# A change to a kernel

A Trainium2 kernel in raw Bass. Each change is traced through the code before it is run; then its result is given, and at the end why.

## The inputs

From the reference program:

~~~python
D_MODEL = 1024
BATCH = 1
SEQ = 512
DEPTH = 1
D_MIX = D_MODEL
ATTN_HEAD_DIM = 64
ATTN_HEADS = (D_MIX // 2) // ATTN_HEAD_DIM
ATTN_KV_HEADS = 2
ATTN_WIDTH = ATTN_HEADS * ATTN_HEAD_DIM
ATTN_KV_WIDTH = ATTN_KV_HEADS * ATTN_HEAD_DIM
WINDOW = 128
BLOCK = 128
ROPE_THETA = 10000.0
GLA_HEADS = 4
GLA_WIDTH = D_MIX - ATTN_WIDTH
GLA_DV = GLA_WIDTH // GLA_HEADS
GLA_DK = GLA_DV // 2
GLA_QK_WIDTH = GLA_HEADS * GLA_DK
GLA_GATE_RANK = 16
GLA_GATE_TAU = 16.0
GLA_CHUNK = 64
D_FF = 2816
PLE_DIM = 256
EPS = 1e-6
IN_SIZES = (ATTN_WIDTH, ATTN_KV_WIDTH, ATTN_KV_WIDTH,
            GLA_QK_WIDTH, GLA_QK_WIDTH, GLA_WIDTH, GLA_GATE_RANK, GLA_WIDTH)
D_IN = sum(IN_SIZES)
DEPTH_2 = 2
CHUNK = 64
Q_BLOCK = 128
ROPE_THETA_2 = 500000.0
ROPE_FRACTION = 4
NORM_EPS = 1e-6
N_MIXERS = 2
DIFF_HEAD_DIM = 64
DIFF_HEADS = D_MODEL // (2 * DIFF_HEAD_DIM)
DIFF_V_DIM = 2 * DIFF_HEAD_DIM
DSA_HEAD_DIM = 64
DSA_HEADS = D_MODEL // DSA_HEAD_DIM
DSA_Q_RANK = D_MODEL // 4
def setup_inputs(seed=0):
    out = dict(first_inputs(seed))
    for name, value in second_inputs(seed + 1).items():
        if name != "x":
            out[name + "_2"] = value
    return out
def setup_inputs(seed=0):
    import zlib
    import numpy as np
    out = dict(_drawn_inputs(seed))
    spreads = {}
    factors = {'q_norm': 7.131,
     'k_norm': 6.378,
     'attn_sinks': 7.237,
     'gla_b_gate': 2.745,
     'ple_gate_norm': 4.716,
     'norm_mix_2': 2.681,
     'norm_mlp_2': 2.733,
     'diff_q_norm_2': 5.074,
     'diff_k_norm_2': 5.011,
     'diff_lam_k1_2': 6.801,
     'diff_subln_2': 4.07,
     'dsa_cq_norm_2': 7.723,
     'dsa_q_norm_2': 8.0,
     'dsa_k_norm_2': 8.0}
    for name, (base, spread) in spreads.items():
        noise = np.random.default_rng([zlib.crc32(name.encode()), seed]).standard_normal(out[name].shape)
        drawn = base * np.exp(spread * noise) if base else spread * noise
        out[name] = __import__('jax').numpy.asarray(drawn.astype(out[name].dtype))
    for name, factor in factors.items():
        out[name] = (out[name] * factor).astype(out[name].dtype)
    return out
~~~

## The kernel

This version passes the check below. Parts that the changes do not touch are left out, as marked.

~~~python
from contextlib import ExitStack
import math
import numpy as np
import concourse.bass as bass
from concourse import mybir
F32 = mybir.dt.float32
F32R = mybir.dt.float32r
BF16 = mybir.dt.bfloat16
I32 = mybir.dt.int32
U8 = mybir.dt.uint8
ALU = mybir.AluOpType
ACT = mybir.ActivationFunctionType
AX = mybir.AxisListType
P = 128
D = 1024
S = 512
KT = D // P
NT = S // P
BC = 256
EPS = 1e-6
BIG = 1e30
HD = 64
# ... lines 23 to 31 left out
PAIR_UNITS = [(g, n) for g in range(KT) for n in (3, 2, 1, 0)]
MASK_UNITS = [(g, n) for n in range(1, NT) for g in range(KT)]
# ... lines 34 to 100 left out
    at, n = {}, 0
# ... lines 102 to 119 left out
def program(nc, io, out):
    at = plan()
    NB = at["end"]
    ctx = ExitStack()
    with ctx:
# ... lines 125 to 147 left out
        xg2_hi, xg2_lo, h2_hi, h2_lo, free_x2, free_h2 = h_hi, h_lo, xg_hi, xg_lo, free_h, free_x
# ... lines 149 to 156 left out
        buf_d = sb("buf_d", [P, 2, S])
# ... lines 158 to 161 left out
        rs_sq = sb("rs_sq", [P, P])
# ... lines 163 to 187 left out
        eps_rest = sm[:, 78:79]
        sm0 = sb("sm0", [P, 6, 8])
        psum = ctx.enter_context(nc.psum_tensor("psum", [P, 8, S], F32))
        bank = [psum[:, i, :] for i in range(8)]
        TILES = {"gq": 5, "gla": 4, "dq": 8, "dk": 8, "sua": 4, "sub": 4, "cq": 2, "kx": 1, "sk": 8, "sq": 8}
        def use(name, kind, v=0):
            if name in ("a2", "a3"):
                per = {"_oc": KT, "_hi": 0}.get(kind, KT * NT)
                return sem("pairs" + kind), v + (per if name == "a3" else 0)
            users = {"_hi": ("gla", "sua", "sub", "cq"), "_rot": ("gq",), "_sin": ("gq",), "_cos": ("gq",),
                     "_out": ("gq", "gla", "sua", "sub", "cq")}.get(kind, tuple(TILES))
            each = {"_rms": lambda n: 1, "_rs": lambda n: 1, "_sq": lambda n: (TILES[n] + 1) // 2,
                    "_msq": lambda n: (TILES[n] + 1) // 2}.get(kind, TILES.get)
            return sem("norm" + kind), v + sum(each(n) for n in users[:users.index(name)])
# ... lines 202 to 211 left out
        def load(e, c, j, src, nk=KT, cols=BC):
            if c >= 2 or not isinstance(j, int):
                e.wait_ge(sem("lo_done"), 2 * j + (c - 1))
            dst = w_raw[:, c % 2, :].rearrange("p (k f) -> p k f", f=BC)[:, 0:nk, 0:cols]
            e.dma_start(dst, src).then_inc(sem(f"landed{c % 2}"), 16)
# ... lines 217 to 235 left out
        def hi_first(e, c, h):
            e.wait_ge(sem(f"landed{c}") if h else sem(f"first{c}"), 16)
            cols = slice(h * KT * BC // 2, (h + 1) * KT * BC // 2)
            ins = e.activation(w_hi[:, c, cols], w_raw[:, c, cols], ACT.Copy)
            ins.then_inc(sem("hi_done") if h else sem("hi_first"), 1)
        def lo_first(e, c, h):
            e.wait_ge(sem("hi_done") if h else sem("hi_first"), c + 1)
            cols = slice(h * KT * BC // 2, (h + 1) * KT * BC // 2)
            ins = e.tensor_tensor(w_lo[:, c, cols], w_raw[:, c, cols], w_hi[:, c, cols].bitcast(F32), ALU.subtract)
            ins.then_inc(sem("lo_done") if h else sem("lo_first"), 1)
        def hi_part(e, c, q):
# ... lines 247 to 250 left out
            ins = e.activation(w_hi[:, c % 2, cols], w_raw[:, c % 2, cols], ACT.Copy)
            ins.then_inc(sem("hi_done") if q == 3 else sem("hi_part"), 1)
        def lo_part(e, c, q):
            if q == 3:
                e.wait_ge(sem("hi_done"), c + 1)
            else:
                e.wait_ge(sem("hi_part"), q + 1)
            cols = slice(q * 2 * BC, (q + 1) * 2 * BC)
            ins = e.tensor_tensor(w_lo[:, c % 2, cols], w_raw[:, c % 2, cols], w_hi[:, c % 2, cols].bitcast(F32),
                                  ALU.subtract)
            if q == 3:
                ins.then_inc(sem("lo_done"), 1)
# ... lines 263 to 291 left out
        cq_hi, cq_lo = h2_lo[:, 0:2, :], h2_lo[:, 2:4, :]
# ... lines 293 to 295 left out
        p0 = [b[:, :, :] for b in (buf_c, buf_d)]
# ... lines 297 to 307 left out
        gkx, qx1, qx2, qx3 = buf_d[:, :, :], free_h[:, 4:6, :], free_h[:, 6:8, 256:512], free_h[:, 6:8, 0:128]
# ... lines 309 to 329 left out
        GN = {
# ... lines 331 to 343 left out
            "sua": dict(tiles=[(q2[:, t, :], t, t, gcol[:, 3:4]) for t in range(4)], sel=1,
                        pairs=[q2[:, 2 * i:2 * i + 2, :] for i in range(2)]),
            "sub": dict(tiles=[(q2[:, 4 + t, :], 4 + t, t, gcol[:, 3:4]) for t in range(4)], sel=1,
                        pairs=[q2[:, 4 + 2 * i:6 + 2 * i, :] for i in range(2)]),
            "cq": dict(tiles=[(cq[:, t, :], t, 0, gains[:, G_CQ + t:G_CQ + t + 1]) for t in range(2)], sel=2, pairs=[cq]),
        }
        def squares(name, i):
            if name == "sq":
                return GN[name]["pairs"][i]
            return {"sua": (buf_a, buf_b), "sub": (buf_c, sq)}.get(name, (sq,) * 4)[i]
        def stat_rows(name):
# ... lines 355 to 362 stand in the diff
            return (h_hi, h_lo) if p < 4 else (h2_hi, h2_lo)
        def ngain(p, t):
            g = NORM_GAIN[p] + t
            return gains[:, g:g + 1]
        block = ctx.enter_context(nc.Block())
        @block.sync
        def _(sp):
            def load_first(c, h, w):
                k0 = h * KT // 2
                dst = w_raw[:, c, :].rearrange("p (k f) -> p k f", f=BC)[:, k0:k0 + KT // 2, :]
                sp.dma_start(dst, rows(w, k0, KT // 2)[:, :, 0:BC]).then_inc(sem(f"landed{c}") if h else sem(f"first{c}"), 16)
# ... lines 374 to 392 left out
            def ffn(name, groups, wg, wu, wd, skip=0, between=None):
                f0 = 0
                for g, tiles in enumerate(groups):
# ... lines 396 to 412 left out
                    if between and g == 0:
                        between()
# ... lines 415 to 436 left out
            sp.dma_start(arena[0:1, 1024:1536].bitcast(I32), io["positions_2"]).then_inc(sem("p_in"), 16)
# ... lines 438 to 444 left out
            def gather(r, name, z, i):
                if name == "sq":
                    sp.wait_ge(*((sem("up_copied"), 7) if i == 0 else (sem("evac"), at["dsa"] + 8)))
                else:
                    sp.wait_ge(*use(name, "_nrm", 4 * i + 4))
# ... lines 450 to 492 left out
            sp.wait_ge(*use("kx", "_nrm", 1))
# ... lines 494 to 528 left out
        def _(pe):
# ... lines 530 to 535 left out
            def begin(c, j=0):
                wait_lo(pe, c, j)
                if c >= 2 or not isinstance(j, int):
                    pe.wait_ge(sem("evac"), 2 * j + (c - 1))
# ... lines 540 to 553 left out
            def tok_part(c, m, width, per_bank, after=None, a=(xg_hi, xg_lo), mid=None, two_done=None):
                for t in range(NT):
                    dst = two(c, m + t // per_bank)[:, (t % per_bank) * width:(t % per_bank + 1) * width]
                    ts = slice(t * P, (t + 1) * P)
                    for k in range(KT):
                        last = mm3(dst, (a[0][:, k, ts], a[1][:, k, ts]), wtile(c, k, m, width), k == 0, k == KT - 1)
# ... lines 560 to 567 left out
            def tok_blk(c, after=None, a=(xg_hi, xg_lo), mid=None, two_done=None):
                begin(c)
# ... lines 570 to 580 left out
            def ffn(name, groups, p, gated, between=None, before_down=None, last_down=None):
                for g, tiles in enumerate(groups):
# ... lines 583 to 598 left out
                    if last_down and g == len(groups) - 1:
                        last_down(c, waits)
                        continue
# ... lines 602 to 604 left out
                    if between and g < 2:
                        between(g)
            def gn_stat(name, i):
                d = GN[name]
                pe.wait_ge(*((sem("q_sq"), i + 1) if name == "sq" else use(name, "_sq", i + 1)))
                if i == 0 and use(name, "_rms")[1]:
                    pe.wait_ge(*use(name, "_rms"))
                for j in range(d["pairs"][i].shape[1]):
                    idx = d["tiles"][2 * i + j][2]
                    undivided = name in ("sua", "sub")
                    first, final = 2 * i + j == 0, 2 * i + j == len(d["tiles"]) - 1 and not undivided
                    for n in range(NT):
                        last = mm(stat_rows(name)[32 * n:32 * n + 32, :], sel[:, d["sel"], 14 - 2 * idx:46 - 2 * idx],
                                  squares(name, i)[:, j, n * P:(n + 1) * P], first, final)
                if undivided and i == 1:
                    half = ("sua", "sub").index(name)
                    pe.wait_ge(sem("eps_s0"), 4 * half + 4)
                    for n in range(NT):
                        last = mm(stat_rows(name)[32 * n:32 * n + 8, :],
                                  eps_s0[:, half, NT - 1 - n, :], ident[:], False, True)
                last.then_inc(use(name, "_msq")[0], 1)
            def rotate(i):
                pe.wait_ge(*use("gq", "_nrm", i + 1))
# ... lines 628 to 630 left out
            def gn_step(name, i, rope=False):
                idx = GN[name]["tiles"][i][2]
                if i == 0:
                    pe.wait_ge(*use(name, "_rs", 1))
                    if name in SHARED:
                        pe.wait_ge(sem("rs_shared"), SHARED.index(name) + 1)
# ... lines 637 to 645 stand in the diff
            def rope_turn(r):
                pe.wait_ge(*packed(r))
                if r:
                    pe.wait_ge(sem("rope_sin"), r)
                mm(bank[5], rot[:], buf_a[:, r % 2, :]).then_inc(sem("rope_rot"), 1)
            def first_blocks():
# ... lines 652 to 655 left out
                for k0 in (0, 4):
                    for i in range(2):
                        if k0 == 0:
                            pe.wait_ge(sem("lo_first"), i + 1)
                        else:
                            begin(c + i)
# ... lines 662 to 679 left out
            ffn("ffn1", GROUPS1, 0, True, between=setup)
# ... lines 681 to 685 left out
            gn_stat("gq", 0)
            begin(c + 2)
# ... lines 688 to 690 left out
            gn_stat("gq", 1)
            blk(c + 3, ms=(0,))
            gn_stat("gq", 2)
# ... lines 694 to 700 left out
            tok_blk(c + 6, after=lambda t: gn_step("gq", t, rope=True))
            tok_blk(c + 7, after=lambda t: gn_step("gq", 4, rope=True) if t == 0 else rotate(4) if t == 1 else None)
            blk(c + 8)
            def a1_scores(u):
# ... lines 705 to 707 left out
                for half in range(2):
                    dst = bank[a1_bank(u) + half]
                    if u % 2 == 0:
                        mm(dst, ident_bf[:], first_mask, True, False)
                    else:
                        mm(dst.rearrange("p (b k) -> p b k", b=2), ident_bf[:],
# ... lines 714 to 906 left out
            def pairs_attention(name, dsa, early=False):
                units = MASK_UNITS if dsa else PAIR_UNITS
                def score_bank(u, cc):
                    return bank[2 * ((u + 1) % 2) + cc]
                def scores(u):
                    g, n = units[u]
                    w = (n + 1) * P
                    if u >= 2:
                        pe.wait_ge(*use(name, "_exp", u - 1))
# ... lines 916 to 929 left out
                    for cc in range(2):
                        dst = score_bank(u, cc)
                        if dsa:
                            last = mm(dst[:, 0:w], ident_bf[:], kmask[:, n - 1, 0:w], False, True)
                        else:
                            last = mm(dst[:, n * P:w], ident_bf[:], chunk_mask, False, True)
                    last.then_inc(use(name, "_s")[0], 1)
                def transposes(u):
                    g, n = units[u]
                    pe.wait_ge(*use(name, "_exp" if dsa else "_prob", u + 1))
                    if dsa:
                        if u >= 1:
                            pe.wait_ge(*use(name, "_ptc", u))
# ... lines 943 to 948 left out
                    else:
                        if u >= 2:
                            pe.wait_ge(*use(name, "_ptc", u - 1))
                        if u == 1:
                            pe.wait_ge(sem("rope_sin"), 4)
                        for J in range(n + 1):
                            last = pe.transpose(bank[4 + u % 2][:, J * P:(J + 1) * P],
                                                free_x2[:, 6 + u % 2, J * P:(J + 1) * P], ident[:])
                    last.then_inc(use(name, "_t")[0], 1)
                def values(u):
                    g, n = units[u]
                    pe.wait_ge(*use(name, "_ptc", u + 1))
# ... lines 961 to 964 left out
                    elif u % NT == 0 and u >= 2 * NT:
                        pe.wait_ge(*use(name, "_oc", u // NT - 1))
                    for J in range(n + 1):
                        for cc in range(2 if dsa else 1):
                            if dsa:
                                dst = bank[6][HD * cc:HD * cc + HD, u % NT * P:(u % NT + 1) * P]
                                v = v2[:, J, (2 * g + cc) * HD:(2 * g + cc + 1) * HD]
                            else:
                                dst, v = bank[6 + g % 2][:, n * P:(n + 1) * P], v2[:, J, g * P:(g + 1) * P]
                            row = 8 + 2 * (u % 2) + cc if dsa else 8 + u % 4
                            last = mm(dst, v, free_x2[:, row, J * P:(J + 1) * P], J == 0, J == n)
# ... lines 976 to 993 left out
                for u in range(len(units)):
                    if u + 2 < len(units):
                        scores(u + 2)
                    if not dsa and u == 21:
                        pe.wait_ge(*use(name, "_ptc", u - 1))
                        gn_stat("sua", 0)
                        gn_stat("sua", 1)
                    transposes(u)
                    if dsa and u % NT == 3:
                        spread_sums(u // NT)
# ... lines 1004 to 1009 stand in the diff
                if t == 2:
                    pe.wait_ge(sem("evac"), c + 11)
                    pairs_attention("a2", False, early=True)
            tok_blk(c + 11, mid=lambda t: rope_turn(3) if t == 3 else None, a=xg(4), after=first_pair,
                    two_done=sem("v_two"))
            pairs_attention("a2", False)
            def wout2_half(i, ks):
                w = at["wout2"] + i
                for k in ks:
# ... lines 1019 to 1042 stand in the diff
                last = wout2_half(0, (k,))
                if k == 4:
                    gn_step("sub", 3)
            last.then_inc(sem("pe_blk"), 1)
            wout2_half(1, range(4, KT)).then_inc(sem("pe_blk"), 1)
            wout("wout2", 5, {}, first=2)
            ffn("mlp0", GROUPS2, 5, False)
# ... lines 1050 to 1062 left out
            def up(c, n_tiles, width, after=None):
                begin(c)
# ... lines 1065 to 1080 left out
            def in_k1(k):
                if k == 1:
                    widx_rows()
                if k == 2:
                    gn_step("kx", 0)
                if k == 3:
                    rope_turn(PACK["qi"])
                if k == 5:
                    gn_stat("sk", 0)
                if k == 6:
                    rope_turn(PACK["kx"])
            def in_k2(k):
# ... lines 1093 to 1096 left out
                if k == 4:
                    gn_stat("sk", 1)
                if k >= 6:
                    dots(2, (2 * k - 12, 2 * k - 11))
            def in_k3(k):
# ... lines 1102 to 1105 left out
                if k == 6:
                    gn_stat("sk", 2)
            def in_uq(t):
                if t == 2:
                    gn_stat("sk", 3)
            def first_scores(h):
                pe.wait_ge(*turned_back(PACK["sk"] + h))
                if h == 0:
                    pe.wait_ge(*use("sk", "_nrm", 8))
# ... lines 1115 to 1126 left out
            def first_transposes(h):
                pe.wait_ge(sem("n0_prob"), h + 1)
                for g in range(4):
                    for cc in range(2):
                        part = slice(g * P, (g + 1) * P)
                        last = pe.transpose(bank0(h)[:, cc, part], p0[h][:, cc, part], ident[:])
                last.then_inc(sem("n0_t"), 1)
            def first_values(h):
                pe.wait_ge(sem("n0_ptc"), h + 1)
                pe.wait_ge(sem("evac"), c + 10 + 2 * h)
                for g in range(4):
                    for cc in range(2):
                        head, part = 2 * (4 * h + g) + cc, slice(g * P, (g + 1) * P)
# ... lines 1140 to 1142 left out
            def in_v(b, i):
# ... lines 1144 to 1153 left out
                if j == 10:
                    pe.wait_ge(*use("sq", "_rms", 1))
                    pe.transpose(bank[4][:, P:2 * P], rs_sq[:], ident[:]).then_inc(sem("rs_t"), 1)
# ... lines 1157 to 1180 left out
            def last_blocks(c, waits):
# ... lines 1182 to 1186 left out
                for dst, m, cols in last_outs:
                    for k in range(KT):
                        last = mm3(dst, wtile(c + 3, k, m), (a[0][:, k, cols], a[1][:, k, cols]), k == 0, k == KT - 1)
# ... lines 1190 to 1192 left out
        def _(act):
# ... lines 1194 to 1207 left out
            def ffn(name, groups, p, gated, p_next, between=None, before_down=None):
                stats(p)
                for g, tiles in enumerate(groups):
                    c, h0, s0 = at[name, g, "up"], hcount[0], scount[0]
                    hcount[0] += tiles // 2
                    def gated_pair(j, first=False):
# ... lines 1214 to 1220 left out
                        a(hidden(p)[0][:, bass.ds(2 * j, 2), :], buf_d[:], ACT.Copy).then_inc(sem("h_hi_done"), 1)
                        hi(act, c + 3, j)
                    def square_pair(j, first=False):
                        if first:
                            hi(act, c + 2, j)
                        for s_ in range(2):
                            act.wait_ge(sem("hmul"), 2 * j + (h0 + s_ + 1))
                            a(hidden(p)[0][:, bass.ds(4 * j + 2 * s_, 2), :], buf_d[:], ACT.Copy).then_inc(sem("h_hi_done"), 1)
# ... lines 1229 to 1246 left out
                    if between and g < 2:
                        between(g)
            def sqrt_table():
                a(sm[:, 70:71], eps[:], ACT.Sqrt)
            def gn_square(name, i):
                src = GN[name]["pairs"][i]
                if name not in ("sua", "sub") and use(name, "_msq", i)[1]:
                    act.wait_ge(*use(name, "_msq", i))
                a(squares(name, i)[:, 0:src.shape[1], :], src, ACT.Square).then_inc(use(name, "_sq")[0], 1)
            def gn_rms(name):
                act.wait_ge(*use(name, "_msq", len(GN[name]["pairs"])))
                if use(name, "_rs")[1]:
                    act.wait_ge(*use(name, "_rs"))
                if name in ("sua", "sub"):
                    ins = a(rs_sq[:], stat_rows(name), ACT.Sqrt, bias=eps_rest)
                else:
                    ins = a(rs_sq[:], stat_rows(name), ACT.Sqrt, bias=eps[:])
                ins.then_inc(use(name, "_rms")[0], 1)
            def gn_spread_hi(name):
                act.wait_ge(sem("rs_rounded"), SHARED.index(name) + 1)
# ... lines 1267 to 1274 stand in the diff
                act.wait_ge(sem("angles"), k + 1)
                a(sin_t[:], sin_t[:], ACT.Sin)
                a(cos_t[:], cos_t[:], ACT.Sin).then_inc(sem("tables"), 1)
            def setup(g):
                if g == 0:
                    return
# ... lines 1281 to 1294 left out
            ffn("ffn1", GROUPS1, 0, True, 1, between=setup)
# ... lines 1296 to 1312 left out
            for i in range(9):
# ... lines 1314 to 1317 left out
                if i == 4:
                    act.wait_ge(sem("gate_mm"), 2)
                    gn_rms("gq")
# ... lines 1321 to 1377 left out
            def wout(name, p):
                c = at[name]
                for i in range(4):
                    if name in ("wout1", "wout2") and i == 0:
# ... lines 1382 to 1385 left out
                    if name not in ("wout1", "wout2") or i:
# ... lines 1387 to 1412 left out
            ffn("ffn2", GROUPS1, 2, True, 3, between=embed, before_down=embed_down)
# ... lines 1414 to 1424 left out
            for i in range(11):
# ... lines 1426 to 1429 left out
                if i in (3, 7):
                    gn_rms("dk" if i == 7 else "dq")
# ... lines 1432 to 1437 left out
            def pairs_attention(name, dsa):
                units = MASK_UNITS if dsa else PAIR_UNITS
                def exp(u):
                    w, so = (units[u][1] + 1) * P, 8 * (u % (4 if dsa else 8))
# ... lines 1442 to 1444 left out
                    for cc in range(2):
                        g, n = units[u]
                        row = probs3(u, cc, n) if dsa else free_h2[:, 8 + cc, 0:w] if u == 0 else free_x2[:, 2 * (u % 3) + cc, 0:w]
# ... lines 1448 to 1452 left out
                    last.then_inc(use(name, "_exp")[0], 1)
                def ptc(u):
                    w = (units[u][1] + 1) * P
                    act.wait_ge(*use(name, "_t", u + 1))
                    if u >= (2 if dsa else 4):
                        act.wait_ge(*use(name, "_pv", u - 1 if dsa else u - 3))
# ... lines 1459 to 1464 stand in the diff
                    if dsa:
                        act.wait_ge(sem("a3_raw"), g + 1)
                        n, g0 = 1 + g // 2, 4 * (g % 2)
                        a(h2_hi[:, g0:g0 + 4, n * P:(n + 1) * P], buf_c[:, g % 2, :].rearrange("p (a q) -> p a q", q=P),
                          ACT.Copy).then_inc(use(name, "_hi")[0], 1)
# ... lines 1470 to 1477 stand in the diff
                exp(0)
                if dsa:
                    v_copies(c + 11, 3 * BC, (2, 3))
                else:
                    v_last()
                exp(1)
                for u, (g, n) in enumerate(units):
                    if dsa:
                        ptc(u)
                    if u + 2 < len(units):
# ... lines 1488 to 1492 left out
                    if dsa and u % NT == 3:
                        act.wait_ge(sem("a3_spread"), u // NT + 1)
                        a(buf_d[:, u // NT % 2, :], bank[7], ACT.Copy).then_inc(sem("a3_rows"), 1)
                    if dsa and u == 0:
                        first_out(1)
                    if not dsa and u in (1, 3, 5, 7):
# ... lines 1499 to 1512 stand in the diff
            ffn("mlp0", GROUPS2, 5, False, 6)
            c = at["dsa"]
            stats(6)
            def relus(n, heads=range(8)):
                for hh in heads:
                    u, w = 8 * (n - 1) + hh, (n + 1) * P
# ... lines 1519 to 1522 left out
            def up_copies(b, n, dst, done=0, between=None):
                for t in range(n):
# ... lines 1525 to 1528 left out
                    a(dst[:, t, :], pair_bank(b, t), ACT.Copy).then_inc(sem("up_copied") if t < n - 1 else sem("evac"), 1)
                    if between:
                        between(t)
# ... lines 1532 to 1540 left out
            gn_rms("cq")
            hi(act, c + 3)
            gn_split("cq", cq_hi)
# ... lines 1544 to 1546 left out
            up_copies(c + 3, 4, qi, between=lambda t: gn_rms("kx") if t == 2 else None)
# ... lines 1548 to 1558 left out
            def uq_tile(t):
# ... lines 1560 to 1563 left out
                ins = a(sq_sq[:, t, :], pair_bank(c + 7, t), ACT.Square)
                if t % 2:
                    ins.then_inc(sem("q_sq"), 1)
                ins = a(q2[:, t, :], pair_bank(c + 7, t), ACT.Copy, scale=gcol[:, 2:3])
                ins.then_inc(sem("up_copied") if t < KT - 1 else sem("evac"), 1)
            for t in range(KT):
# ... lines 1570 to 1578 left out
                if t == 4:
                    gn_rms("sk")
            def first_exp(h):
                act.wait_ge(sem("n0_m"), h + 1)
                for cc in range(2):
                    for g in range(4):
                        i, part = 4 * cc + g, slice(g * P, (g + 1) * P)
                        head = 2 * (4 * h + g) + cc
                        last = a(p0[h][:, cc, part], bank0(h)[:, cc, part], ACT.Exp, scale=rs_q[:, 0, head:head + 1],
# ... lines 1588 to 1613 left out
        def _(dve):
            chain = [0]
            def link(ins):
                chain[0] += 1
                ins.then_inc(sem("dve_chain"), 1)
                dve.wait_ge(sem("dve_chain"), chain[0])
            def tt(o, x, y, op):
                return dve.tensor_tensor(o, x, y, op)
            def stt(o, x, s_, y, op0, op1):
                return dve.scalar_tensor_tensor(out=o, in0=x, scalar=s_, in1=y, op0=op0, op1=op1)
            def ts(o, x, s1, s2, op0, op1=None):
                if op1 is None:
                    return dve.tensor_scalar(o, x, s1, None, op0)
                return dve.tensor_scalar(o, x, s1, s2, op0, op1)
# ... lines 1628 to 1631 left out
            def stats(p):
                dve.wait_ge(sem("rms"), p + 1)
                link(dve.reciprocal(rstd[:], rstd[:]))
                if p in (1, 4, 6):
                    link(dve.reciprocal(rstd_tok[:], rstd_tok[:]))
            def evac_scaled(c, dst, j=0, ms=(0, 1)):
                dve.wait_ge(sem("pe_blk"), 2 * j + (c + 1))
                for m in ms:
                    last = tt(dst[:, m, :], two(c, m), rstd[:], ALU.mult)
                last.then_inc(sem("evac"), 1)
            def evac_tok(c, dst, f0):
                dve.wait_ge(sem("pe_blk"), c + 1)
                for t in range(NT):
                    last = ts(dst[:, t, f0:f0 + BC], two(c, t // 2)[:, (t % 2) * BC:(t % 2 + 1) * BC],
                              rstd_tok[:, t:t + 1], None, ALU.mult)
                last.then_inc(sem("evac"), 1)
            def residual(c, i, scale, p_next):
# ... lines 1649 to 1651 left out
                for m in range(2):
                    t = 2 * i + m
                    last = stt(x_res[:, t, :], two(c + i, m), scale, x_res[:, t, :], ALU.mult, ALU.add)
                last.then_inc(sem("evac"), 1)
                split_first = c + i in (at["wout1"], at["wout2"])
# ... lines 1657 to 1664 left out
            def ffn(name, groups, p, gated, scale, p_next, between=None, before_down=None, in_down=None):
                hid_hi, hid_lo = hidden(p)
                stats(p)
                for g, tiles in enumerate(groups):
                    c, h0, s0 = at[name, g, "up"], hcount[0], scount[0]
                    hcount[0] += tiles // 2
                    def gated_pair(j, first=False):
# ... lines 1672 to 1676 left out
                        tt(buf_d[:], buf_b[:], buf_c[:], ALU.mult).then_inc(sem("hmul"), 1)
                        dve.wait_ge(sem("h_hi_done"), j + (h0 + 1))
                        tt(hid_lo[:, bass.ds(2 * j, 2), :], buf_d[:], hid_hi[:, bass.ds(2 * j, 2), :].bitcast(F32),
                           ALU.subtract).then_inc(sem("h_done"), 1)
                        lo(dve, c + 3, j)
                    def square_pair(j, first=False):
                        if first:
                            lo(dve, c + 2, j)
                        for s_ in range(2):
                            evac_scaled(c + s_, buf_b, j)
                            dve.wait_ge(sem("evac"), 2 * j + (c + s_ + 1))
                            stt(buf_d[:], buf_b[:], 0.0, buf_b[:], ALU.max, ALU.mult).then_inc(sem("hmul"), 1)
                            dve.wait_ge(sem("h_hi_done"), 2 * j + (h0 + s_ + 1))
                            ht = bass.ds(4 * j + 2 * s_, 2)
                            tt(hid_lo[:, ht, :], buf_d[:], hid_hi[:, ht, :].bitcast(F32),
# ... lines 1692 to 1705 left out
                        residual(c, i, scale, p_next if g == len(groups) - 1 else None)
                        if in_down:
                            in_down(g, i)
                    if between and g < 2:
                        between(g)
            def rs_clear():
# ... lines 1712 to 1718 stand in the diff
                    dve.wait_ge(sem("rs_rounded"), SHARED.index(name) + 1)
                else:
                    link(ins)
                link(tt(rs_part[:, 1, :], rs_sq[:], rs_part[:, 0, :].bitcast(F32), ALU.subtract))
                for n in range(NT):
                    for part in ((1,) if name in SHARED else range(2)):
# ... lines 1725 to 1738 stand in the diff
                tt(buf_b[:, i % 2, :], bank[4 + i % 2], sin_t[:], ALU.mult).then_inc(use("gq", "_sin")[0], 1)
                dve.wait_ge(*use("gq", "_sin", i + 1))
                dve.wait_ge(*use("gq", "_cos", i + 1))
                tt(o, buf_b[:, i % 2, :], buf_c[:, i % 2, :], ALU.add).then_inc(use("gq", "_out")[0], 1)
            def gq_rope(part):
                tiles = GN["gq"]["tiles"]
                for i in part:
# ... lines 1746 to 1750 left out
            def rope_sin(r):
# ... lines 1752 to 1754 left out
                tt(buf_b[:, r % 2, :], bank[5], sin_t[:], ALU.mult).then_inc(sem("rope_sin"), 1)
            def rope_add(r):
                dve.wait_ge(sem("rope_sin"), r + 1)
                dve.wait_ge(sem("rope_cos"), r + 1)
                tt(buf_b[:, r % 2, :], buf_b[:, r % 2, :], buf_a[:, r % 2, :], ALU.add).then_inc(sem("rope_sum"), 1)
# ... lines 1760 to 1762 left out
            def gn_split(name, dhi, dlo, rsqrt=True):
                if rsqrt:
                    gn_rsqrt(name)
                tiles = GN[name]["tiles"]
                gn_scale(name, 0)
                for i, (z, o, idx, g) in enumerate(tiles):
                    if i >= 3 and i + 1 < len(tiles):
                        dve.wait_ge(*use(name, "_out", i - 2))
                    if i + 1 < len(tiles):
                        gn_scale(name, i + 1)
                    dve.wait_ge(*use(name, "_hi", i + 1))
                    tt(dlo[:, o, :], scaled(name, i), dhi[:, o, :].bitcast(F32), ALU.subtract).then_inc(use(name, "_out")[0], 1)
# ... lines 1775 to 1778 left out
            def angles(k):
                dve.wait_ge(sem("pos_mm"), k + 1)
                ang, turns, r = buf_a[:, 0, :], buf_a[:, 1, :], buf_b[:, 0, :]
                link(ts(ang, bank[7], 1024.0, inv[:, k:k + 1], ALU.mult, ALU.mult))
                link(ts(turns, ang, 1 / TWO_PI, ROUND, ALU.mult, ALU.add))
                link(ts(turns, turns, -ROUND, None, ALU.add))
                left, src = TWO_PI, ang
                for _ in range(3):
                    part = few_bits(left)
                    link(stt(r, turns, -part, src, ALU.mult, ALU.add))
                    left, src = left - part, r
                link(stt(r, turns, -left, r, ALU.mult, ALU.add))
                link(ts(sin_t[:], r, 3.1415925, -3.1415925, ALU.min, ALU.max))
                link(stt(cos_t[:], sin_t[:], -1.0, sin_t[:], ALU.mult, ALU.max))
                ts(cos_t[:], cos_t[:], -1.0, math.pi / 2, ALU.mult, ALU.add).then_inc(sem("angles"), 1)
            def setup(g):
                if g == 1:
                    dve.wait_ge(sem("lam_exp"), 1)
                    link(ts(no_sinks, bank[6][:, 8:16], -1024.0, None, ALU.mult))
                    link(tt(gcol[:, 4:5], sm[:, 75:76], sm[:, 74:75], ALU.subtract))
                    link(ts(gcol[:, 4:5], gcol[:, 4:5], -LAM_INIT, None, ALU.add))
# ... lines 1800 to 1806 left out
                link(dve.tensor_copy(mask_bf[:], arena[:, 0:5 * P]))
                tt(sm[:, 64:65], gains[:, G_LQ:G_LQ + 1], gains[:, G_LK:G_LK + 1], ALU.mult)
                ts(sm[0:8, 66:74], ident[0:8, 0:8], gains[0:8, G_SINK:G_SINK + 1], None, ALU.mult).then_inc(sem("lam_prod"), 1)
# ... lines 1810 to 1838 left out
            tt(glr, two(c + 3, 0)[0:16, :], rstd[0:16, :], ALU.mult).then_inc(sem("evac"), 1)
# ... lines 1840 to 1850 left out
            stt(buf_c[:], buf_a[:], -1.0, buf_a[:], ALU.mult, ALU.max).then_inc(sem("gate_abs"), 1)
# ... lines 1852 to 1866 left out
            def gla_args(l):
# ... lines 1868 to 1870 left out
                tt(odd(ql[l], l), b[:, :, 1, :], ref, ALU.subtract).then_inc(sem("gla_d"), 1)
            def gla_keys(l):
                dve.wait_ge(sem("gla_e"), (2, 4, 5, 8, 9, 10, 11)[FORMED.index(l)])
                ke = blocks(flat(kl[l]), l)[:, :, 0, :]
                tt(ke, ke, blocks(flat(gk), l)[:, :, 0, :], ALU.mult).then_inc(sem("gla_k"), 1)
# ... lines 1876 to 1904 left out
            tt(gkx, gkx, gk, ALU.mult).then_inc(sem("gla_kx"), 1)
            def a1_max(h):
# ... lines 1907 to 1914 left out
                tt(sm[:, so + 12:so + 16].rearrange("p (a b) -> p a b", b=2), low, sink, ALU.subtract).then_inc(sem("a1_m"), 1)
            def a1_norm(h):
# ... lines 1917 to 1921 left out
                tt(pv, pv, sm[:, so + 8:so + 12].unsqueeze(2).to_broadcast([P, 4, 2 * P]), ALU.mult).then_inc(sem("a1_prob"), 1)
            def a1_lo(t):
                dve.wait_ge(sem("a1_hi"), t + 1)
                tt(h_lo[:, t, :], bank[6 + t % 2], h_hi[:, t, :].bitcast(F32), ALU.subtract).then_inc(sem("a1_out"), 1)
# ... lines 1926 to 1976 left out
            for h in range(4):
# ... lines 1978 to 1980 left out
                stt(gla_o[:, h, :], bank[4 + h], gains[:, G_GLA:G_GLA + 1], gog[:, h, :], ALU.mult, ALU.mult).then_inc(sem("gla_oc"), 1)
# ... lines 1982 to 1987 left out
            def embed(g):
                if g == 0:
                    lo(dve, at["proj"] + 2)
                    dve.wait_ge(sem("p_in"), 32)
                    dve.tensor_copy(pos_row, arena[0:1, 1024:1536].bitcast(I32)).then_inc(sem("pos_f32"), 1)
# ... lines 1993 to 2007 left out
            for i in range(4):
# ... lines 2009 to 2012 left out
                for t in (2 * i, 2 * i + 1):
                    tt(x_res[:, t, :], x_res[:, t, :], emb[:, t, :], ALU.add).then_inc(sem("ple_x"), 1)
# ... lines 2015 to 2046 left out
            def v_first(turn):
                dve.wait_ge(sem("v_two"), turn)
                for t in (0, 1):
                    last = ts(v2[:, t, 3 * BC:4 * BC], two(c + 11, 0)[:, t * BC:(t + 1) * BC], rstd_tok[:, t:t + 1], None, ALU.mult)
                last.then_inc(sem("v_rows"), 1)
            def pairs_attention(name, dsa, between=None, early=False):
                units = MASK_UNITS if dsa else PAIR_UNITS
                def smax(u):
                    g, n = units[u]
                    w, so, b = (n + 1) * P, 8 * (u % (4 if dsa else 8)), 2 * ((u + 1) % 2)
                    dve.wait_ge(*use(name, "_s", u + 1))
                    ins = dve.tensor_reduce(sm[:, so:so + 2], psum[:, b:b + 2, 0:w], AX.X, ALU.max, negate=True)
                    if dsa:
                        link(ins)
                        ins = tt(sm[:, so:so + 2], sm[:, so:so + 2], rs_q[:, n, 2 * g:2 * g + 2], ALU.mult)
                    ins.then_inc(use(name, "_m")[0], 1)
                def norm(u):
                    w, so = (units[u][1] + 1) * P, 8 * (u % 8)
                    dve.wait_ge(*use(name, "_exp", u + 1))
                    link(dve.reciprocal(sm[:, so + 5:so + 6], sm[:, so + 3:so + 4]))
                    link(stt(sm[:, so + 4:so + 5], sm[:, so + 2:so + 3], gcol[:, 4:5], sm[:, so + 5:so + 6], ALU.mult, ALU.mult))
                    p0, p1 = (free_x2[:, 2 * (u % 3) + cc, 0:w] if u else free_h2[:, 8 + cc, 0:w] for cc in range(2))
                    d = free_x2[:, 6 + u % 2, 0:w]
                    if u >= 2:
                        dve.wait_ge(*use(name, "_t", u - 1))
                    stt(d, p1, sm[:, so + 4:so + 5], p0, ALU.mult, ALU.add).then_inc(use(name, "_prob")[0], 1)
                    if u % NT == NT - 1:
                        g = u // NT
                        s0 = sm[:, 32 * (g % 2):32 * (g % 2) + 32].rearrange("p (j e) -> p j e", e=8)[:, :, 2:3].to_broadcast([P, NT, 2])
                        stt(eps_s0[:, g // 4, :, 2 * (g % 4):2 * (g % 4) + 2], s0, eps[:], s0, ALU.mult, ALU.mult).then_inc(sem("eps_s0"), 1)
                def recips(q):
                    dve.wait_ge(*use(name, "_exp", NT * q + 4))
                    dve.reciprocal(recip3[:, q % 2, :], sums3[:, q % 2, :]).then_inc(sem("a3_recip"), 1)
                def divide(q):
                    dve.wait_ge(*use(name, "_pv", NT * q + 4))
                    dve.wait_ge(sem("a3_rows"), q + 1)
                    if q >= 2:
                        dve.wait_ge(*use(name, "_oc", q - 1))
                    tt(buf_c[:, q % 2, :], bank[6], buf_d[:, q % 2, :], ALU.mult).then_inc(sem("a3_raw"), 1)
                def out_tile(g):
                    dve.wait_ge(*use(name, "_hi", g + 1))
                    n, g0 = 1 + g // 2, 4 * (g % 2)
                    part = slice(n * P, (n + 1) * P)
                    tt(h2_lo[:, g0:g0 + 4, part], buf_c[:, g % 2, :].rearrange("p (a q) -> p a q", q=P),
                       h2_hi[:, g0:g0 + 4, part].bitcast(F32), ALU.subtract).then_inc(use(name, "_oc")[0], 1)
# ... lines 2092 to 2098 left out
                for u, (g, n) in enumerate(units):
# ... lines 2100 to 2103 left out
                    if u + 2 < len(units):
# ... lines 2105 to 2107 left out
                    if between:
                        between(u)
                    if dsa and u % NT == 1 and u > NT:
                        out_tile(u // NT - 1)
                if dsa:
                    divide(len(units) // NT - 1)
                    out_tile(len(units) // NT - 1)
            v_first(1)
# ... lines 2116 to 2123 stand in the diff
            ffn("mlp0", GROUPS2, 5, False, 1.0, 6)
            c = at["dsa"]
            stats(6)
            rs_clear()
            def halves(n, v):
                return v.rearrange("p (a k) -> p a k", a=2) if n == 3 else v
            def score_row(n):
                row = index_score[n]
                return (row, row[:, 1, P:2 * P]) if n == 3 else (row[:, 0:(n + 1) * P], row[:, n * P:(n + 1) * P])
            def index_sum(n, between=None):
                w = (n + 1) * P
                sc, last = score_row(n)
                for hh in range(8):
                    u = 8 * (n - 1) + hh
                    dve.wait_ge(sem("dot_relu"), u + 1)
                    if hh == 0:
                        ts(sc, halves(n, buf_c[:, u % 2, 0:w]), widx[:, n, 0:1], None, ALU.mult).then_inc(sem("dot_acc"), 1)
                    else:
                        dve.wait_ge(sem("dot_acc"), u)
                        stt(sc, halves(n, buf_c[:, u % 2, 0:w]), widx[:, n, hh:hh + 1], sc, ALU.mult, ALU.add).then_inc(sem("dot_acc"), 1)
                    if between:
                        between(hh)
                dve.wait_ge(sem("dot_acc"), 8 * n)
                link(tt(last, last, chunk_mask, ALU.add))
# ... lines 2148 to 2157 left out
            def mask(n):
                ts(halves(n, kmask[:, n - 1, 0:(n + 1) * P]), score_row(n)[0], -2e38, -BIG, ALU.is_gt,
# ... lines 2160 to 2162 left out
            gn_rsqrt("cq")
            evac_scaled(c + 1, k2[:, 0:2, :])
            lo(dve, c + 3)
            gn_split("cq", cq_hi, cq_lo, rsqrt=False)
            evac_scaled(c + 2, kw.unsqueeze(1), ms=(0,))
            lo(dve, c + 4)
            gn_rsqrt("kx")
# ... lines 2170 to 2185 left out
            index_sum(2, between=in_sum2)
# ... lines 2187 to 2191 left out
            index_sum(3, between=in_sum3)
# ... lines 2193 to 2195 left out
            link(dve.tensor_copy(w_hi[:, (c + 8) % 2, KT * BC // 2:KT * BC], w_raw[:, (c + 8) % 2, KT * BC // 2:KT * BC]))
            take(1, 4)
            lo(dve, c + 8)
            gn_rsqrt("sk")
# ... lines 2200 to 2219 left out
            dve.reciprocal(rs_q[:], bank[4][:, P:2 * P].rearrange("p (n r) -> p n r", r=32)[:, :, 0:16]).then_inc(sem("rs_q"), 1)
            take(2, 2)
            def first_max(h):
# ... lines 2223 to 2229 left out
                tt(m, m, rs, ALU.mult).then_inc(sem("n0_m"), 1)
            def first_norm(h):
# ... lines 2232 to 2234 left out
                tt(heads8(p0[h]), heads8(p0[h]), r.unsqueeze(2).to_broadcast([P, 8, P]), ALU.mult).then_inc(sem("n0_prob"), 1)
            def first_lo(h):
                dve.wait_ge(sem("n0_hi"), h + 1)
                tt(h2_lo[:, 4 * h:4 * h + 4, 0:P], bank[6 + h].rearrange("p (a q) -> p a q", q=P),
                   h2_hi[:, 4 * h:4 * h + 4, 0:P].bitcast(F32), ALU.subtract).then_inc(sem("n0_oc"), 1)
# ... lines 2240 to 2267 left out
            for i, (src, m, cols) in enumerate(last_outs):
                dve.wait_ge(sem("out_mm"), i + 1)
                tt(x_res[:, KT - 2 + m, cols], src, x_res[:, KT - 2 + m, cols], ALU.add).then_inc(sem("out_sum"), 1)
        @block.gpsimd
        def _(pool):
            def add_squares(ready, done, r0, d0, dst):
                for t in range(1, KT):
                    pool.wait_ge(sem(ready), r0 + t + 1)
                    if t == 1:
                        ins = pool.tensor_tensor(dst, sq[:, 0, :], sq[:, 1, :], ALU.add)
                    else:
                        pool.wait_ge(sem(done), d0 + t - 1)
                        ins = pool.tensor_tensor(dst, dst, sq[:, t % 2, :], ALU.add)
                    ins.then_inc(sem(done), 1)
            def fin(p):
                add_squares("sq_done", "ssq_done", 8 * p, 7 * p, ssq[:])
            def gq_cos():
                for i in range(5):
                    pool.wait_ge(*use("gq", "_nrm", i + 1))
# ... lines 2287 to 2323 left out
            def lo_parts(c):
# ... lines 2325 to 2327 left out
                for q in range(4):
                    part = slice(q * S, (q + 1) * S)
# ... lines 2330 to 2357 left out
~~~

## The check

Each version is built for the chip and then run in the instruction-level simulator with its race detector on. The run must end, and the outputs must be finite and agree with the reference within bounds. A version can fail by a data race, a semaphore race, a deadlock, NaN or inf, wrong values, a read of memory that it has not written, or a refusal by the build. The simulator fills memory that was never written with NaN and refuses most reads of bytes that still belong to an earlier tile.

## Change 1, to the kernel above

~~~diff
--- before.py
+++ after.py
@@ -355,8 +355,11 @@
             return bank[5][:, 3 * P:4 * P] if name == "sua" else bank[4][:, 0:P]
         def scaled(name, i):
             return (buf_a, buf_b)[0 if name == "gq" else i // 2 % 2][:, i % 2, :]
-        def spread_bank(i):
-            return bank[6 + i % 2]
+        def spread_bank(name, i):
+            if name == "sua":
+                return bank[(0, 1, 5, 6)[i]]
+            return bank[7 - i % 2] if name == "sub" else bank[6 + i % 2]
+        sua_stat = free_x2[:, 8 + 21 % 4, 3 * P:4 * P]
         def xg(p):
             return (xg_hi, xg_lo) if p < 4 else (xg2_hi, xg2_lo)
         def hidden(p):
@@ -637,9 +640,9 @@
                 if (name, i) == ("sk", 0):
                     pe.wait_ge(sem("dot_relu"), 24)
                 before = use(name, "_nrm", i - 1)
-                if before[1] > 0:
+                if before[1] > 0 and name != "sua":
                     pe.wait_ge(*before)
-                dst = spread_bank(i)
+                dst = spread_bank(name, i)
                 mm(dst, spread[:, idx * P:(idx + 1) * P], rs_hi[:]).then_inc(use(name, "_bc")[0], 1)
                 if rope and i >= 1:
                     rotate(i - 1)
@@ -1004,6 +1007,10 @@
                     lag = 1 if dsa else 2
                     if u >= lag:
                         values(u - lag)
+                if not dsa:
+                    pe.wait_ge(*use(name, "_exp", len(units)))
+                    gn_step("sua", 0)
+                    gn_step("sua", 1)
                 for u in range(len(units) - lag, len(units)):
                     values(u)
             def first_pair(t):
@@ -1019,24 +1026,23 @@
                     for m in range(2):
                         last = mm3(two(w, m), wtile(w, k, m), (h2_hi[:, k, :], h2_lo[:, k, :]), k == 0, k == KT - 1)
                 return last
+            gn_step("sua", 2)
+            pe.wait_ge(*use("a2", "_oc", 7))
+            gn_step("sua", 3)
             gn_stat("sub", 0)
-            pe.wait_ge(*use("a2", "_oc", 7))
-            gn_step("sua", 0)
-            gn_stat("sub", 1)
-            gn_step("sua", 1)
-            gn_step("sua", 2)
             begin(at["wout2"])
             for k in range(4):
                 pe.wait_ge(*use("sua", "_out", k + 1))
                 wout2_half(0, (k,))
                 if k == 0:
-                    gn_step("sua", 3)
-            begin(at["wout2"] + 1)
-            wout2_half(1, (0, 1))
-            gn_step("sub", 0)
-            wout2_half(1, (2,))
+                    begin(at["wout2"] + 1)
+                    pe.wait_ge(*use("sua", "_nrm", 2))
+                wout2_half(1, (k,))
+                if k == 0:
+                    gn_stat("sub", 1)
+                if k == 2:
+                    gn_step("sub", 0)
             gn_step("sub", 1)
-            wout2_half(1, (3,))
             gn_step("sub", 2)
             for k in range(4, KT):
                 pe.wait_ge(*use("sub", "_out", k - 3))
@@ -1267,8 +1273,10 @@
                 for n in range(NT):
                     last = a(rs_hi[0:16, n * P:(n + 1) * P], rs_part[32 * n:32 * n + 16, 0, :], ACT.Copy)
                 last.then_inc(sem("rs_shared"), 1)
-            def gn_split(name, dst):
+            def gn_split(name, dst, part=range(8)):
                 for i, (z, o, idx, g) in enumerate(GN[name]["tiles"]):
+                    if i not in part:
+                        continue
                     act.wait_ge(*use(name, "_nrm", i + 1))
                     a(dst[:, o, :], scaled(name, i), ACT.Copy).then_inc(use(name, "_hi")[0], 1)
             def tables(k):
@@ -1459,6 +1467,7 @@
                     if dsa:
                         last = a(free_x2[:, 8 + 2 * (u % 2):10 + 2 * (u % 2), 0:w], psum[:, 4:6, 0:w], ACT.Copy)
                     else:
+                        w = S if u == 21 else w
                         last = a(free_x2[:, 8 + u % 4, 0:w], bank[4 + u % 2][:, 0:w], ACT.Copy)
                     last.then_inc(use(name, "_ptc")[0], 1)
                 def out_tile(g):
@@ -1470,8 +1479,6 @@
                     else:
                         act.wait_ge(*use(name, "_pv", 4 * (g + 1)))
                         a(q2[:, g, :], bank[6 + g % 2], ACT.Copy).then_inc(use(name, "_oc")[0], 1)
-                        if g == KT - 1:
-                            gn_spread_hi("sua")
                         if g % 2:
                             act.wait_ge(*use(name, "_oc", g + 1))
                             gn_square(("sua", "sub")[g // 4], g // 2 % 2)
@@ -1499,14 +1506,15 @@
                         hi_part(act, at["diff"] + 13, u // 2)
                     if dsa and 4 <= u < 8:
                         hi_part(act, at["dsa"] + 13, u - 4)
-                    if not dsa and u == 30:
-                        sqrt_table()
+                    if not dsa and u == 28:
+                        gn_spread_hi("sua")
                 if not dsa:
-                    gn_rms("sua")
+                    gn_split("sua", h2_hi, (0,))
                 out_tile(len(units) // NT - 1)
             pairs_attention("a2", False)
+            gn_split("sua", h2_hi, (1, 2, 3))
+            sqrt_table()
             gn_rms("sub")
-            gn_split("sua", h2_hi)
             gn_spread_hi("sub")
             gn_split("sub", h2_hi)
             wout("wout2", 5)
@@ -1712,7 +1720,8 @@
                 link(dve.memset(rs_hi[:].bitcast(F32), 0.0))
             def gn_rsqrt(name):
                 dve.wait_ge(*use(name, "_rms", 1))
-                link(dve.reciprocal(rs_sq[:], rs_sq[:]))
+                if name != "sua":
+                    link(dve.reciprocal(rs_sq[:], rs_sq[:]))
                 ins = dve.tensor_copy(rs_part[:, 0, :], rs_sq[:])
                 if name in SHARED:
                     ins.then_inc(sem("rs_rounded"), 1)
@@ -1725,14 +1734,23 @@
                         last = dve.tensor_copy(rs_hi[32 * part:32 * part + 16, n * P:(n + 1) * P],
                                                rs_part[32 * n:32 * n + 16, part, :])
                 last.then_inc(use(name, "_rs")[0], 1)
+            def sua_seed():
+                dve.wait_ge(*use("a2", "_ptc", 22))
+                ins = ts(rs_sq[:].bitcast(I32), sua_stat.bitcast(I32), -0.5, 1597463007.0, ALU.mult, ALU.add)
+                link(ins)
+            def sua_newton():
+                t = buf_d[:, 1, 0:P]
+                link(tt(t, rs_sq[:], rs_sq[:], ALU.mult))
+                link(stt(t, t, -0.5, sua_stat, ALU.mult, ALU.mult))
+                link(stt(rs_sq[:], t, 1.5, rs_sq[:], ALU.add, ALU.mult))
             def gn_scale(name, i):
                 z, o, idx, g = GN[name]["tiles"][i]
                 dve.wait_ge(*use(name, "_bc", i + 1))
                 o = scaled(name, i) if isinstance(o, int) else o
                 if g is None:
-                    ins = tt(o, spread_bank(i), z, ALU.mult)
+                    ins = tt(o, spread_bank(name, i), z, ALU.mult)
                 else:
-                    ins = stt(o, spread_bank(i), g, z, ALU.mult, ALU.mult)
+                    ins = stt(o, spread_bank(name, i), g, z, ALU.mult, ALU.mult)
                 ins.then_inc(use(name, "_nrm")[0], 1)
             def gq_out(i, o):
                 dve.wait_ge(*use("gq", "_rot", i + 1))
@@ -2116,8 +2134,18 @@
             pairs_attention("a2", False, early=True)
             rope_sin(3)
             dve.wait_ge(sem("pe_blk"), c + 12)
-            pairs_attention("a2", False, between=lambda u: lo_part(dve, c + 13, u // 2 - 1) if u in (3, 5, 7, 9) else None)
-            gn_split("sua", h2_hi, h2_lo)
+            def in_a2(u):
+                if u in (3, 5, 7, 9):
+                    lo_part(dve, c + 13, u // 2 - 1)
+                if u == 23:
+                    sua_seed()
+                if u in (24, 25, 26):
+                    sua_newton()
+                if u == 27:
+                    dve.sem_inc(use("sua", "_rms")[0], 1)
+                    gn_rsqrt("sua")
+            pairs_attention("a2", False, between=in_a2)
+            gn_split("sua", h2_hi, h2_lo, rsqrt=False)
             gn_split("sub", h2_hi, h2_lo)
             for i in range(4):
                 residual(at["wout2"], i, 1.0, 5)
~~~

### Trace

1. The hunks, in order.
   - `spread_bank(name, i)` puts sua in banks 0, 1, 5, 6 and sub in 7, 6, 7, 6. `sua_stat` is `free_x2[:, 9, 384:512]`.
   - PE `gn_step` drops the `_nrm` wait for sua and uses the new banks.
   - PE issues sua steps 0 and 1 before the last `values`, after `_exp` 32.
   - PE tail: sua steps 2 and 3, sub statistics and the wout2 halves are interleaved anew.
   - ACT `gn_split` gains `part`.
   - ACT `ptc(21)` copies 512 columns.
   - ACT drops `gn_spread_hi("sua")` from `out_tile`, drops `gn_rms("sua")`, spreads at u == 28, and splits tile 0 before the last `out_tile`.
   - DVE `gn_rsqrt` skips the reciprocal for sua.
   - DVE adds `sua_seed` and `sua_newton`, using `rs_sq` and `buf_d[:, 1, 0:P]`.
   - DVE `in_a2` runs the seed at 23, Newton steps at 24, 25 and 26, and `sem_inc` on `_rms` plus `gn_rsqrt` at 27.

2. Does `ptc(21)` carry the statistics intact? `PAIR_UNITS[21]` is g = 5, n = 2, so its transposes write bank 5 columns 0:384. At u == 21 PE waits `_ptc` 20, so unit 19 has left bank 5, and then runs both `gn_stat("sua")` calls into `bank[5][:, 3*P:4*P]` before `transposes(21)`. The ACT copy waits `_t` 22 and reads all 512 columns into row 8 + 21 % 4 = 9. TensorE matmuls complete in program order per the Trainium skill's TensorE page, so the wait covers the statistics. Columns 384:512 are written and complete.

3. Is row 9, columns 384:512 overwritten before DVE finishes? Units 25 and 29 also use row 9, and both have n = 2, width 384. The seed waits `_ptc` 22, which is the copy of unit 21. `norm` writes rows 6 and 7 only. The region stays stable.

4. Bank reuse by the sua steps. `score_bank(31, cc)` is 2*(32 % 2) + cc = 0, 1, and `pe.wait_ge(*use(name, "_exp", len(units)))` comes after the last exp, hence after its `smax`. Bank 5 was last filled by `transposes(31)`, and `values(31)` waits `_ptc` 32 before step 2. Bank 6 in step 3 follows `_oc` 7, the copy of group 6. All four close.

5. Bank reuse by sub. Sub step 0 writes bank 7, read by `out_tile(7)`. `gn_stat("sub", 1)` precedes it and waits for the second sub square, which ACT issues after `_oc` 8. Sub step 1 writes bank 6 after `before`, whose value includes all four sua `_nrm` counts. Closed by those waits.

6. Could the new ordering deadlock? ACT at u == 28 waits `rs_rounded`, which DVE raises in `in_a2(27)`. By then DVE needs at most `smax(29)` and unit 29's exp, which ACT issues at its u == 27 when the loop runs exp(u+2). ACT tile 0 needs `_nrm` 1; DVE reaches `gn_scale("sua", 0)` after its attention loop, and PE issues step 0 once `_exp` 32 and both rs semaphores stand. No cycle appears in the printed lines.

7. The `_rms` increment moves to `dve.sem_inc`. The preceding Newton ends in `link`, which waits for completion, so the bare increment announces finished data. The later ACT increment in `gn_rms("sub")` waits `_rs` through sua, so it follows. Counts for `gn_stat("sub", 0)` agree.

8. Now the arithmetic. What do the rows of the statistic hold? For sua, idx is 0 to 3, and the stationary slice `sel[:, 1, 14 - 2*idx : 46 - 2*idx]` gives 32 output rows. The window shifts two rows per tile, filling rows 2*idx and 2*idx + 1, so rows 0 to 7. The eps product `eps_s0[:, half, NT - 1 - n, :]` writes only `32*n : 32*n + 8`. What keeps rows 8 to 31 of each quadrant away from zero? The old path did it with `bias=eps_rest` in `ACT.Sqrt`, unlike the plain `eps[:]` of the norms other than sua and sub. The setup of `sel` and `eps_rest` is left out, but the two-row shift and that separate bias both point to rows 8 to 31 being exactly zero.

9. `ptc(21)` uses `ACT.Copy` without a bias, and the seed reads `sua_stat` directly. So `eps_rest` no longer enters for sua. Is x = 0 harmless in the new iteration?
   - Seed: 0 * -0.5 + 1597463007, rounded in fp32 to 1597463040, stored as int32 0x5f375a00, which reads as about 1.32e19.
   - Newton 1: t = y*y = 1.746e38, finite. t * -0.5 * 0 = -0. y = 1.5 * 1.32e19 = 1.98e19.
   - Newton 2: t = y*y = 3.93e38, above the fp32 maximum 3.403e38, so t = inf. The `stt` then forms (inf * -0.5) * 0 = NaN, and y becomes NaN.
   - Newton 3 keeps NaN.

   The zero rows turn NaN at u == 25.

10. Do those rows stay unused? `gn_rsqrt("sua")` copies all of `rs_sq` to `rs_part`. ACT copies `rs_part[32*n:32*n + 16, 0, :]` into `rs_hi[0:16]`, and DVE copies 16 rows of part 1 to `rs_hi[32:48]`. Rows 8 to 15 carry NaN in both. `gn_step` multiplies `spread[:, idx*P:(idx+1)*P]` by all of `rs_hi[:]`; a zero weight times NaN is NaN, so every spread column is NaN. `gn_scale` passes it to `scaled`, then `h2_hi`, wout2 and `x_res`. Nothing masks it.

11. Do rows 0 to 7 come out right? They hold a positive mean square plus eps*s0². Three Newton steps from the magic seed converge to fp32 level, and the seed's rounding by 33 units is negligible. The true rows are good, so the fault lies in the padding rows.

12. Remaining places. `buf_d[:, 1, 0:P]` has no printed user in the pair attention. For wout2, DVE issues `gn_scale(1)` before the first sua `_out`, so bank 0 and 1 readers are done, and `_nrm` 2 is waited on again. The seed's operands are SBUF views of 4-byte types, legal for VectorE; its int32 input passes through fp32, enough for a seed.

13. Ordering, banks and counts hold in the printed lines. The fault met first, on every schedule, is the lost `eps_rest`: zero padding rows overflow in the second Newton step and become NaN, and the spread matmul distributes it to the output. The remaining doubt is the unseen contents of `sel`. The forecast is NaN.

Verdict before the run: it produces NaN or inf (chance of passing: 9 in 100).

### Result

The version produced NaN or inf.

~~~text
NonfiniteError: buf_d has 12288 nonfinite elements, 75%
~~~

## Trying a fix

Step 9 found this. `buf_d` is named because `sua_newton` keeps `t` there. Its 128 by 128 values make 12288 exactly 75%, the 24 zero rows of each 32. The seed needs a positive floor under `sua_stat`, below the real rows' eps term.

~~~diff
--- before.py
+++ after.py
@@ -1737,4 +1737,5 @@
             def sua_seed():
                 dve.wait_ge(*use("a2", "_ptc", 22))
+                link(ts(sua_stat, sua_stat, 1e-12, None, ALU.max))
                 ins = ts(rs_sq[:].bitcast(I32), sua_stat.bitcast(I32), -0.5, 1597463007.0, ALU.mult, ALU.add)
                 link(ins)
~~~

With the floor, padding rows give roots near 1e6 and squares near 1e12, so all three Newton steps stay finite and zero spread weights cancel them. Real rows hold at least about 1e-6 and do not change. `link` orders the in-place write, and later copies into row 9 stop at column 384. The remaining risk is a race or bank fault in the rearranged tail that the early NaN hid. Chance of passing: 73 in 100.

The patched version passed the check.

The run confirms the floor and shows no second fault behind the NaN; the patched version was not run on a chip. It cures the fault with one more linked VectorE operation; `eps_rest`, which the change had already dropped for sua, does not come back. "later copies into row 9 stop at column 384" holds in a2 only: with `dsa` set, n = 3 units copy 512 columns. The bound of 1e-6 and the zero spread weights rest on left-out lines.

## Why change 1 failed

The deciding rule is fp32 arithmetic, from the code and the Trainium skill's VectorE page (FP32 internal): a square beyond the fp32 maximum is inf, and inf times zero is NaN. Before the change, `bias=eps_rest` in `gn_rms` kept the padding rows positive ahead of the root and the reciprocal.

A chip would likely be harmed (not run): the next `stt` forms inf times zero, and rows 8 to 15 pass through `rs_part` into `rs_hi`, which the spread matmul reads whole.

The trace in hindsight. The forecast was right and so was its cause. Steps 8 and 9 decided it. The message names only `buf_d`: the inf of the second `tt` and the NaN of the `stt` after it both land in `t`, and the message does not say which of the two was met.

Step 12 is false in "`buf_d[:, 1, 0:P]` has no printed user in the pair attention": `divide` reads `buf_d[:, q % 2, :]` and ACT writes it, though only when `dsa` is set, so a2 is untouched.

Step 8 inferred the zero rows, because the setup of `sel` and `eps_rest` is left out; the share of bad rows and the pass with a floor support that. The patched version keeps the new banks, the waits, the `ptc(21)` copy and the bare `dve.sem_inc`, so its pass supports steps 2 to 7. Step 10's spread to `x_res` was not run.

To carry over. When a reciprocal square root moves from an activation with a bias to a seed and Newton steps, check which padding rows that bias kept from zero, and work the seed by hand for input 0 through every step the kernel runs, to see whether each intermediate stays finite.
